# A change to a kernel

A Trainium2 kernel in Tile. Each change is traced through the code before it is run; then its result is given, and at the end why.

## The inputs

From the reference program:

~~~python
D_MODEL = 1024
BATCH = 1
SEQ = 2048
DEPTH = 1
N_MIXERS = 2
EPS = 1e-6
ATT_Q_HEADS = 16
ATT_KV_HEADS = 4
ATT_GROUP = ATT_Q_HEADS // ATT_KV_HEADS
ATT_HEAD_DIM = 64
WINDOW = 128
ATT_BLOCK = 128
REL_BUCKETS = 32
REL_MAX_DIST = 128
RET_HEADS = 4
RET_QK_DIM = D_MODEL // RET_HEADS
RET_V_DIM = 2 * RET_QK_DIM
RET_CHUNK = 128
ROPE_BASE = 10000.0
FFN_HIDDEN = -(-8 * D_MODEL // (3 * 256)) * 256
kernel_name = 'hybrid_swa_sink_retention_encoder'
_drawn_inputs = setup_inputs
def setup_inputs(seed: int = 0) -> dict:
    key = jax.random.key(seed)
    ks = jax.random.split(key, 20)
    D = D_MODEL
    n_att = (DEPTH + N_MIXERS - 1) // N_MIXERS
    n_ret = DEPTH // N_MIXERS
    f32 = jnp.float32
    def w(k, shape, fan_in, scale=1.0):
        return jax.random.normal(k, shape, f32) * (scale * fan_in ** -0.5)
    att_qkv_w = (ATT_Q_HEADS + 2 * ATT_KV_HEADS) * ATT_HEAD_DIM
    ret_in_w = 2 * RET_HEADS * RET_QK_DIM + 2 * RET_HEADS * RET_V_DIM
    gam = 1.0 - np.exp(np.linspace(math.log(1 / 32), math.log(1 / 512), RET_HEADS))
    base_logit = jnp.asarray(np.log(gam / (1.0 - gam)), f32)
    return {
        'x': jax.random.normal(ks[0], (BATCH, SEQ, D), f32),
        'c': jax.random.normal(ks[1], (BATCH, D), f32),
        'rel_bias': jax.random.normal(ks[2], (REL_BUCKETS, ATT_Q_HEADS), f32) * 0.5,
        'att_w_qkv': w(ks[3], (n_att, D, att_qkv_w), D),
        'att_w_o': w(ks[4], (n_att, ATT_Q_HEADS * ATT_HEAD_DIM, D), ATT_Q_HEADS * ATT_HEAD_DIM),
        'att_sink': jax.random.normal(ks[5], (n_att, ATT_Q_HEADS), f32),
        'ret_w_in': w(ks[6], (n_ret, D, ret_in_w), D),
        'ret_w_o': w(ks[7], (n_ret, RET_HEADS * RET_V_DIM, D), RET_HEADS * RET_V_DIM),
        'ret_decay_fwd': base_logit[None] + 0.1 * jax.random.normal(ks[8], (n_ret, RET_HEADS), f32),
        'ret_decay_bwd': base_logit[None] + 0.1 * jax.random.normal(ks[9], (n_ret, RET_HEADS), f32),
        'ada_w': w(ks[10], (DEPTH, D, 6 * D), D, 0.5),
        'ada_b': 0.02 * jax.random.normal(ks[11], (DEPTH, 6 * D), f32),
        'mix_norm_pre': 1.0 + 0.05 * jax.random.normal(ks[12], (DEPTH, D), f32),
        'mix_norm_post': 1.0 + 0.05 * jax.random.normal(ks[13], (DEPTH, D), f32),
        'ffn_norm_pre': 1.0 + 0.05 * jax.random.normal(ks[14], (DEPTH, D), f32),
        'ffn_norm_post': 1.0 + 0.05 * jax.random.normal(ks[15], (DEPTH, D), f32),
        'ffn_w_in': w(ks[16], (DEPTH, D, 2 * FFN_HIDDEN), D),
        'ffn_w_out': w(ks[17], (DEPTH, FFN_HIDDEN, D), FFN_HIDDEN),
    }
def setup_inputs(seed=0):
    import zlib
    import numpy as np
    out = dict(_drawn_inputs(seed))
    spreads = {}
    factors = {'att_sink': 8.0,
     'mix_norm_pre': 4.959,
     'mix_norm_post': 3.444,
     'ffn_norm_pre': 3.089,
     'ffn_norm_post': 4.093}
    for name, (base, spread) in spreads.items():
        noise = np.random.default_rng([zlib.crc32(name.encode()), seed]).standard_normal(out[name].shape)
        drawn = base * np.exp(spread * noise) if base else spread * noise
        out[name] = __import__('jax').numpy.asarray(drawn.astype(out[name].dtype))
    for name, factor in factors.items():
        out[name] = (out[name] * factor).astype(out[name].dtype)
    return out
~~~

## The kernel

This version passes the check below.

~~~python
from contextlib import ExitStack
import numpy as np
import concourse.bass as bass
import concourse.tile as tile
from concourse import mybir
from concourse._compat import with_exitstack
from concourse.masks import make_identity
F32 = mybir.dt.float32
F32R = mybir.dt.float32r
AF = mybir.ActivationFunctionType
ALU = mybir.AluOpType
PSUM = bass.MemoryType.PSUM
DRAM = bass.MemoryType.DRAM
P = 128
S = 2048
D = 1024
KT = D // P
CH = 512
NCH = S // CH
NB = S // P
JB = CH // P
HEADS = 16
KVH = 4
GRP = 4
DH = 64
WIN = 128
QKV_N = (HEADS + 2 * KVH) * DH
NQ = QKV_N // P
HID = 2816
HT = HID // P
PARTS = [3, 3, 3, 3, 3, 3, 2, 2]
HALF = 1024
CPH = HALF // CH
EPS = 1e-6
RLEN = 4 * P - 1
NBUCK = 32
NORD = [8, 9, 0, 1, 2, 3, 4, 10, 11, 5, 6, 7]
WAVE = 7
C1 = WAVE * P
C2 = QKV_N - C1
MM = 0.216
LAG = 2
FILL = 4.0
HOLD = 2
def f(ap):
    return ap.bitcast(F32)
def row(ap, n):
    return bass.AP(tensor=ap.tensor, offset=ap.offset, ap=[[0, P], [1, n]])
@with_exitstack
def encoder_layer(ctx, tc, a):
    nc = tc.nc
    out = a["out"]
    act, dve, pool, pe, sp = nc.scalar, nc.vector, nc.gpsimd, nc.tensor, nc.sync
    def open_pool(stack, name, bufs=1, side="left", space=None):
        kw = {"space": space} if space is not None else {"side": side}
        return stack.enter_context(tc.tile_pool(name=name, bufs=bufs, reuse_waits="tile", **kw) if space is not DRAM
                                   else tc.tile_pool(name=name, bufs=bufs, space=DRAM))
    const = open_pool(ctx, "const")
    dram = open_pool(ctx, "dram", space=DRAM)
    q_d = [[dram.tile([P, GRP, CH], F32, name=f"q_d{c}_{g}") for g in range(KVH)] for c in range(NCH)]
    k_d = [[dram.tile([P, 2, CH], F32, name=f"k_d{c}_{g}") for g in range(KVH)] for c in range(NCH)]
    v_d = [[dram.tile([P, JB, P], F32, name=f"v_d{c}_{g}") for g in range(KVH)] for c in range(NCH)]
    o_d = [[dram.tile([P, 2, 2, CH], F32, name=f"o_d{c}_{g}") for g in range(KVH)] for c in range(NCH)]
    x1_d = [dram.tile([P, KT, CH], F32, name=f"x1_d{c}") for c in range(NCH)]
    r2_d = [dram.tile([P, CH], F32, name=f"r2_d{c}") for c in range(NCH)]
    tab_d = dram.tile([HEADS, P, RLEN], F32, name="tab_d")
    mod = const.tile([P, 48], F32, name="mod")
    adab = const.tile([P, 48], F32, name="adab")
    gains = const.tile([P, 4, KT], F32, name="gains")
    nsink = const.tile([P, HEADS], F32, name="nsink")
    ones = const.tile([P, P], F32R, name="ones")
    ident = const.tile([P, P], F32, name="ident")
    epsc = const.tile([P, 1], F32, name="epsc")
    coef = const.tile([P, 4, KT], F32, name="coef")
    dve.memset(f(ones), 1.0 / D)
    dve.memset(epsc, EPS)
    make_identity(nc, ident)
    def rstd_of(pl, psp, ptag, acc, tag):
        hi = pl.tile([P, CH], F32R, tag="nhi", name=f"nhi{tag}")
        lo = pl.tile([P, CH], F32R, tag="nlo", name=f"nlo{tag}")
        dve.tensor_copy(hi, acc)
        dve.tensor_tensor(lo, acc, f(hi), ALU.subtract)
        ps = psp.tile([P, CH], F32, tag=ptag, name=f"nst{tag}")
        pe.matmul(ps, ones, hi, start=True, stop=False)
        pe.matmul(ps, ones, lo, start=False, stop=True)
        r = pl.tile([P, CH], F32, tag="nr", name=f"nr{tag}")
        t = pl.tile([P, CH], F32, tag="nsq", name=f"nt{tag}", bufs=2)
        act.activation(r, ps, AF.Ln, bias=epsc)
        act.activation(r, r, AF.Exp, scale=-0.5)
        act.activation(t, r, AF.Square)
        dve.scalar_tensor_tensor(t, ps, EPS, t, ALU.add, ALU.mult)
        dve.tensor_scalar(t, t, -0.5, 1.5, ALU.mult, ALU.add)
        dve.tensor_tensor(r, r, t, ALU.mult)
        return r
    def three(ps, w, h, first=False, last=False):
        pe.matmul(ps, w[0], h[0], start=first, stop=False)
        pe.matmul(ps, w[0], h[1], start=False, stop=False)
        pe.matmul(ps, w[1], h[0], start=False, stop=last)
    def split(hi, lo, src, eng):
        act.copy(hi, src)
        eng.tensor_tensor(lo, src, f(hi), ALU.subtract)
    com = ExitStack()
    xs = open_pool(com, "xs", 8)
    nrm = open_pool(com, "nrm")
    ev = open_pool(com, "ev", 2)
    hs = open_pool(com, "hs", 12)
    class Chunk:
        def __init__(self, c):
            self.c, self.hh = c, [None] * KT
            self.xt = [xs.tile([P, CH], F32, tag="x", name=f"x{c}_{k}") for k in range(KT)]
            for k in range(KT):
                sp.dma_start(self.xt[k], a["xT"][c, :, k, :])
        def squares(self, engs=(pool, dve)):
            c = self.c
            acc = nrm.tile([P, CH], F32, tag="nacc", name=f"nacc{c}")
            for k in range(KT):
                if k == 0:
                    act.activation(acc, self.xt[k], AF.Square)
                else:
                    sq = nrm.tile([P, CH], F32, tag="nsq", name=f"nsq{c}_{k}", bufs=2)
                    act.activation(sq, self.xt[k], AF.Square)
                    engs[k % 2].tensor_tensor(acc, acc, sq, ALU.add)
            self.acc = acc
        def norm(self, psp, ptag):
            self.r = rstd_of(nrm, psp, ptag, self.acc, f"a{self.c}")
        def h(self, k):
            xt, c = self.xt[k], self.c
            dve.tensor_tensor(xt, xt, self.r, ALU.mult)
            act.activation(xt, xt, AF.Identity, bias=mod[:, k:k + 1], scale=coef[:, 0, k:k + 1])
            hi = hs.tile([P, CH], F32R, tag="hi", name=f"hi{c}_{k}")
            lo = hs.tile([P, CH], F32R, tag="lo", name=f"lo{c}_{k}")
            split(hi, lo, xt, dve)
            self.hh[k] = (hi, lo)
    def evac(c, n, ps, psp, ptag):
        t = ev.tile([P, 2, CH], F32R, tag="e", name=f"e{c}_{n}")
        if n < KT:
            act.activation(t[:, 0], ps, AF.Copy, scale=DH ** -0.5)
            dve.scalar_tensor_tensor(t[:, 1], ps, DH ** -0.5, f(t[:, 0]), ALU.mult, ALU.subtract)
            for j in range(2):
                h = 2 * n + j
                dst = q_d[c][h // GRP].rearrange("(i d) h t -> d i h t", i=2)[:, :, h % GRP, :]
                sp.dma_start(dst, f(t[j * DH:(j + 1) * DH]))
        elif n < KT + 2:
            split(t[:, 0], t[:, 1], ps, dve)
            for j in range(2):
                for d in range(2):
                    sp.dma_start(k_d[c][2 * (n - KT) + j][d * DH:(d + 1) * DH], f(t[j * DH:(j + 1) * DH]))
        else:
            vt = ev.tile([P, CH], F32, tag="vt", name=f"vt{c}_{n}", bufs=1)
            act.copy(vt, ps)
            pv = psp.tile([P, CH], F32, tag=ptag, name=f"pvt{c}_{n}")
            for j in range(JB):
                pe.transpose(pv[:, j * P:(j + 1) * P], vt[:, j * P:(j + 1) * P], ident)
            t = t.rearrange("p a b -> p (a b)").rearrange("p (g j i d) -> p g j i d", g=2, j=JB, i=2)
            s = pv.rearrange("p (j g d) -> p g j d", j=JB, g=2)
            for g in range(2):
                act.copy(t[:, g, :, 0, :], s[:, g])
                dve.tensor_tensor(t[:, g, :, 1, :], s[:, g], f(t[:, g, :, 0, :]), ALU.subtract)
                sp.dma_start(v_d[c][2 * (n - KT - 2) + g], f(t[:, g].rearrange("p j i d -> p j (i d)")))
    with ExitStack() as pa:
        w1 = open_pool(pa, "w1", side="right")
        w2 = open_pool(pa, "w2", side="right")
        raws = open_pool(pa, "raws", 4, side="right")
        psA = open_pool(pa, "psA", 8, space=PSUM)
        ch0 = Chunk(0)
        cb = nrm.tile([P, D], F32, name="cb")
        sp.dma_start(cb, row(a["c"], D))
        sp.dma_start(adab, a["ada_b"])
        sp.dma_start(gains, a["gains"])
        act.activation(cb, cb, AF.Silu)
        tc.keep_in_program_order(act.preload_act_table_set("natural_log_exp_and_others"))
        def ada_tile(t, pl):
            w = pl.tile([P, D], F32, tag="raw", name=f"ada{t}")
            sp.dma_start(w, a["ada_w"][t])
            dve.tensor_tensor_reduce(w, w, cb, 1.0, adab[:, t:t + 1], ALU.mult, ALU.add, mod[:, t:t + 1])
        wres = {}
        def w_piece(k, i):
            pl, lo_c, n = ((w1, 0, C1), (w2, C1, C2))[i]
            w = raws.tile([P, D], F32, tag="raw", name=f"wqkv{k}_{i}")
            sp.dma_start(w[:, :n], a["w_qkv"][k, :, lo_c:lo_c + n])
            t = pl.tile([P, 2, n], F32R, name=f"w{i}_{k}")
            split(t[:, 0], t[:, 1], w[:, :n], pool)
            for j in range(n // P):
                wres[k, NORD[lo_c // P + j]] = (t[:, 0, j * P:(j + 1) * P], t[:, 1, j * P:(j + 1) * P])
            return t
        ch0.squares((dve, dve))
        ch0.norm(psA, "mm")
        pss = {n: psA.tile([P, CH], F32, tag="mm", name=f"psq0_{n}") for n in NORD[:WAVE]}
        pieces = {}
        for k in range(KT):
            ada_tile(8 + k, raws)
            ada_tile(k, raws)
            dve.scalar_tensor_tensor(coef[:, 0, k:k + 1], mod[:, 8 + k:9 + k], 1.0, gains[:, 0, k:k + 1],
                                     ALU.add, ALU.mult)
            pieces[k, 0] = w_piece(k, 0)
            ch0.h(k)
            for n in NORD[:WAVE]:
                three(pss[n], wres[k, n], ch0.hh[k], k == 0, k == KT - 1)
        for n in NORD[:WAVE]:
            evac(0, n, pss[n], psA, "mm")
        for k in range(KT):
            pieces[k, 1] = w_piece(k, 1)
        ch1 = Chunk(1)
        ch1.squares()
        def qkv_tile(ch, n):
            ps = psA.tile([P, CH], F32, tag="mm", name=f"psq{ch.c}_{n}")
            for k in range(KT):
                three(ps, wres[k, n], ch.hh[k], k == 0, k == KT - 1)
            evac(ch.c, n, ps, psA, "mm")
        for i, n in enumerate(NORD[WAVE:]):
            qkv_tile(ch0, n)
            if i == 1:
                ch1.norm(psA, "mm")
            if i >= 1:
                ch1.h(2 * i - 2)
                ch1.h(2 * i - 1)
        for i, n in enumerate(NORD):
            qkv_tile(ch1, n)
            if i == 0:
                ch2 = Chunk(2)
                ch2.squares()
            if i == 5:
                ch2.norm(psA, "mm")
            if 7 <= i < 11:
                ch2.h(2 * i - 14)
                ch2.h(2 * i - 13)
            if i == 0:
                sp.dma_start(nsink, row(a["sink"], HEADS))
                dve.tensor_scalar(nsink, nsink, -1.0, None, ALU.mult)
                rb = ev.tile([NBUCK + 1, HEADS], F32, tag="rb", name="rb", bufs=1)
                oh = raws.tile([P, D], F32, tag="raw", name="oh")[:NBUCK + 1, :RLEN]
                tb = nrm.tile([HEADS, CH], F32, tag="nacc", name="tb")[:, :RLEN]
                dve.memset(rb, 1.0)
                sp.dma_start(rb[:NBUCK], a["rel_bias"])
                sp.dma_start(oh, a["onehot"])
                pst = psA.tile([P, CH], F32, tag="mm", name="pst")
                pe.matmul(pst[:HEADS, :RLEN], rb, oh, start=True, stop=True)
                act.copy(tb, pst[:HEADS, :RLEN])
                sp.dma_start(tab_d, tb.rearrange("h (o r) -> h o r", o=1).to_broadcast([HEADS, P, RLEN]))
    att = ExitStack()
    qkv = open_pool(att, "qkv", 2, side="right")
    bp = open_pool(att, "bp", side="right")
    sm = open_pool(att, "sm", 4, side="right")
    pp = open_pool(att, "pp", LAG + 1, side="right")
    ptp = open_pool(att, "ptp", 4, side="right")
    ob = open_pool(att, "ob", 2, side="right")
    ws = open_pool(com, "ws", 2)
    ada_late = open_pool(com, "adal", 1)
    psF = open_pool(ctx, "psF", 2, space=PSUM)
    psS = open_pool(att, "psS", 3, space=PSUM)
    psT = open_pool(att, "psT", 2, space=PSUM)
    psV = open_pool(att, "psV", 1, space=PSUM)
    bias = {}
    def load_bias(g):
        bt = bp.tile([P, GRP, 3 * P], F32, name=f"bias{g}")
        t0 = tab_d[g * GRP:(g + 1) * GRP]
        sp.dma_start(bt, bass.AP(tensor=t0.tensor, offset=t0.offset + P - 1,
                                 ap=[[RLEN - 1, P], [P * RLEN, GRP], [1, 3 * P]]))
        bias[g] = bt
    loaded = {}
    def load_qkv(c, g):
        q = qkv.tile([P, GRP, CH], F32R, tag="q", name=f"q{c}_{g}")
        sp.dma_start(f(q), q_d[c][g])
        kk = qkv.tile([P, 2, 6 * P], F32R, tag="k", name=f"k{c}_{g}")
        v = qkv.tile([P, 6, P], F32R, tag="v", name=f"v{c}_{g}")
        if c > 0:
            sp.dma_start(f(kk[:, :, :P]), k_d[c - 1][g][:, :, CH - P:])
            sp.dma_start(f(v[:, 0]), v_d[c - 1][g][:, JB - 1])
        sp.dma_start(f(kk[:, :, P:P + CH]), k_d[c][g])
        sp.dma_start(f(v[:, 1:1 + JB]), v_d[c][g])
        if c < NCH - 1:
            sp.dma_start(f(kk[:, :, P + CH:]), k_d[c + 1][g][:, :, :P])
            sp.dma_start(f(v[:, 1 + JB]), v_d[c + 1][g][:, 0])
        loaded[c, g] = (q, kk, v)
    class Unit:
        def __init__(self, c, g, jb):
            self.c, self.g, self.jb = c, g, jb
            b = JB * c + jb
            self.j0 = 1 if b == 0 else 0
            self.j1 = 2 if b == NB - 1 else 3
            self.u = f"{b}_{g}"
            self.first = None
        def scores(self):
            g, jb, u, j0, j1 = self.g, self.jb, self.u, self.j0, self.j1
            n = (j1 - j0) * P
            q, kk, _ = loaded[self.c, g]
            pr = pp.tile([P, GRP, 3 * P + 1], F32, tag="pr", name=f"pr{u}")
            nm = sm.tile([P, GRP], F32, tag="nm", name=f"nm{u}")
            rs = sm.tile([P, GRP], F32, tag="rs", name=f"rs{u}")
            pool.tensor_scalar(pr[:, :, n], nsink[:, g * GRP:(g + 1) * GRP], 1.0, 1.0, ALU.mult, ALU.mult)
            for h in range(GRP):
                ps = psS.tile([P, CH], F32, tag="s", name=f"s{u}_{h}")
                for i in range(2):
                    m = pe.matmul(ps[:, :n], q[:, h, jb * P:(jb + 1) * P], kk[:, i, (jb + j0) * P:(jb + j1) * P],
                                  start=i == 0, stop=i == 1)
                    if h == i == 0:
                        self.first = m.ins
                hh = g * GRP + h
                dve.tensor_tensor_reduce(pr[:, h, :n], ps[:, :n], bias[g][:, h, j0 * P:j1 * P], -1.0,
                                         nsink[:, hh:hh + 1], ALU.add, ALU.min, nm[:, h:h + 1])
                act.activation(pr[:, h, :n + 1], pr[:, h, :n + 1], AF.Exp, bias=nm[:, h:h + 1], scale=-1.0,
                               accum_out=rs[:, h:h + 1])
            dve.reciprocal(rs, rs)
            for h in range(GRP):
                pool.tensor_scalar(pr[:, h, :n], pr[:, h, :n], rs[:, h:h + 1], 1.0, ALU.mult, ALU.mult)
            self.pr = pr
        def values(self):
            c, g, jb, u, j0, j1, pr = self.c, self.g, self.jb, self.u, self.j0, self.j1, self.pr
            v = loaded[c, g][2]
            po = psV.tile([P, CH], F32, tag="o", name=f"o{u}")
            for jj in range(j1 - j0):
                pt = psT.tile([P, CH], F32, tag="t", name=f"t{u}_{jj}")
                for h in range(GRP):
                    pe.transpose(pt[:, h * P:(h + 1) * P], pr[:, h, jj * P:(jj + 1) * P], ident)
                phi = ptp.tile([P, CH], F32R, tag="phi", name=f"phi{u}_{jj}")
                plo = ptp.tile([P, CH], F32R, tag="plo", name=f"plo{u}_{jj}")
                split(phi, plo, pt, dve)
                vv = v[:, jb + j0 + jj, :]
                pe.matmul(po, vv, phi, start=jj == 0, stop=False)
                pe.matmul(po, vv, plo, start=False, stop=jj == j1 - j0 - 1)
            low = ob.tile([DH, CH], F32, tag="low", name=f"low{u}")
            of = ob.tile([P, 2, P], F32, tag="of", name=f"of{u}")
            o2 = ob.tile([P, 2, 2, P], F32R, tag="o2", name=f"o2{u}")
            act.copy(low, po[DH:, :])
            lv = low.rearrange("p (t e q) -> p t e q", e=2, q=P)
            pv = po[:DH, :].rearrange("p (t e q) -> p t e q", e=2, q=P)
            for e in range(2):
                dve.tensor_tensor(of[e * DH:(e + 1) * DH], pv[:, :, e, :], lv[:, :, e, :], ALU.add)
            pool.tensor_scalar(o2[:, 0], of, 1.0, 1.0, ALU.mult, ALU.mult)
            pool.tensor_tensor(o2[:, 1], of, f(o2[:, 0]), ALU.subtract)
            sp.dma_start(o_d[c][g][:, :, :, jb * P:(jb + 1) * P], f(o2))
    def fill_qkv(ch, nxt):
        for i, n in enumerate([8, 9, 10, 11] + list(range(8))):
            raw = ws.tile([P, KT, P], F32, tag="raw", name=f"wsr{ch.c}_{n}")
            ni = NORD.index(n)
            sp.dma_start(raw, a["w_qkv"][:, :, ni * P:(ni + 1) * P].rearrange("k p c -> p k c"))
            w = ws.tile([P, 2, KT, P], F32R, tag="w", name=f"ws{ch.c}_{n}")
            split(w[:, 0], w[:, 1], raw, pool)
            ps = psF.tile([P, CH], F32, tag="mm", name=f"psq{ch.c}_{n}")
            for k in range(KT):
                if ch.hh[k] is None:
                    ch.h(k)
                three(ps, (w[:, 0, k], w[:, 1, k]), ch.hh[k], k == 0, k == KT - 1)
                yield 3 * MM
            evac(ch.c, n, ps, psF, "mm")
            if nxt is not None:
                if i == 0:
                    nxt = nxt()
                elif i == 1:
                    nxt.squares()
                elif i == 6:
                    nxt.norm(psF, "mm")
                elif i >= 8:
                    nxt.h(2 * i - 16)
                    nxt.h(2 * i - 15)
    class OProj:
        def __init__(self, c):
            self.c = c
        def fill(self, prev=None, hold=None):
            c = self.c
            o = []
            for g in range(KVH):
                t = op.tile([P, 2, 2, CH], F32R, tag="o", name=f"ol{c}_{g}")
                sp.dma_start(f(t), o_d[c][g])
                o.append(t)
            acc = yp.tile([P, CH], F32, tag="nacc", name=f"yacc{c}", bufs=2)
            self.acc, self.ys = acc, []
            for n in range(KT):
                raw = wop.tile([P, KT, P], F32, tag="raw", name=f"wor{c}_{n}")
                sp.dma_start(raw, a["w_o"][n])
                w = wop.tile([P, 2, KT, P], F32R, tag="w", name=f"wo{c}_{n}")
                split(w[:, 0], w[:, 1], raw, (pool, dve)[n % 2])
                ps = psF.tile([P, CH], F32, tag="mm", name=f"py{c}_{n}")
                for k in range(KT):
                    t = o[k // 2]
                    with ExitStack() as st:
                        while hold is not None and n >= KT - HOLD and hold() is None:
                            yield None
                        if hold is not None and n >= KT - HOLD and k == 0:
                            st.enter_context(tc.issue_after(hold()))
                        three(ps, (w[:, 0, k], w[:, 1, k]), (t[:, 0, k % 2], t[:, 1, k % 2]), k == 0, k == KT - 1)
                    yield 3 * MM
                y = yp.tile([P, CH], F32, tag="y", name=f"y{c}_{n}", bufs=11)
                act.copy(y, ps)
                self.ys.append(y)
                if n == 0:
                    act.activation(acc, ps, AF.Square)
                else:
                    sq = yp.tile([P, CH], F32, tag="nsq", name=f"ysq{c}_{n}", bufs=2)
                    act.activation(sq, ps, AF.Square)
                    pool.tensor_tensor(acc, acc, sq, ALU.add)
                if prev is not None:
                    prev.finish(n)
            self.o = None
        def finish(self, step):
            c = self.c
            if step == 0:
                self.r = rstd_of(yp, psF, "mm", self.acc, f"o{c}")
            elif 1 <= step < 5:
                if step == 1:
                    self.acc = yp.tile([P, CH], F32, tag="nacc", name=f"xacc{c}", bufs=2)
                acc = self.acc
                for k in (2 * step - 2, 2 * step - 1):
                    xr = yp.tile([P, CH], F32, tag="xr", name=f"xr{c}_{k}", bufs=3)
                    sp.dma_start(xr, a["xT"][c, :, k, :])
                    y = self.ys[k]
                    dve.tensor_tensor(y, y, self.r, ALU.mult)
                    dve.scalar_tensor_tensor(xr, y, coef[:, 1, k:k + 1], xr, ALU.mult, ALU.add)
                    sp.dma_start(x1_d[c][:, k, :], xr)
                    if k == 0:
                        act.activation(acc, xr, AF.Square)
                    else:
                        sq = yp.tile([P, CH], F32, tag="nsq", name=f"xsq{c}_{k}", bufs=2)
                        act.activation(sq, xr, AF.Square)
                        pool.tensor_tensor(acc, acc, sq, ALU.add)
            elif step == 6:
                sp.dma_start(r2_d[c], rstd_of(yp, psF, "mm", self.acc, f"x{c}"))
    def fillers_qkv():
        box = {}
        def third():
            box[3] = Chunk(3)
            return box[3]
        yield from fill_qkv(ch2, third)
        yield from fill_qkv(box[3], None)
    def fillers_o():
        prev = None
        for c in range(NCH - 1):
            oproj[c] = OProj(c)
            yield from oproj[c].fill(prev, (lambda: units[-1].first) if c == NCH - 2 else None)
            prev = oproj[c]
    oproj = {}
    class Budget:
        def __init__(self, gen):
            self.gen, self.due = gen, 0.0
        def pull(self, t):
            self.due += t
            while self.gen is not None and self.due > 0:
                try:
                    t = next(self.gen)
                    if t is None:
                        self.due = 0.0
                        return
                    self.due -= t
                except StopIteration:
                    self.gen = None
        def drain(self):
            self.pull(1e9)
    units = [Unit(c, g, jb) for c in range(NCH) for g in range(KVH) for jb in range(JB)]
    half = len(units) // 2
    fill = Budget(fillers_qkv())
    load_qkv(0, 0)
    load_bias(0)
    for g in range(1, KVH):
        load_bias(g)
    oend = ExitStack()
    op = wop = yp = None
    for i, un in enumerate(units):
        if i == half:
            fill.drain()
            dve.tensor_tensor(coef[:, 1, :], mod[:, 16:24], gains[:, 1, :], ALU.mult)
            dve.scalar_tensor_tensor(coef[:, 2, :], mod[:, 32:40], 1.0, gains[:, 2, :], ALU.add, ALU.mult)
            dve.tensor_tensor(coef[:, 3, :], mod[:, 40:48], gains[:, 3, :], ALU.mult)
            com.close()
            wop = open_pool(oend, "wop", 2)
            op = open_pool(oend, "op", 6)
            yp = open_pool(oend, "yp")
            fill = Budget(fillers_o())
        un.scores()
        if un.jb == 0 and i + JB < len(units):
            nx = units[i + JB]
            load_qkv(nx.c, nx.g)
        if i < half:
            ada_tile(16 + i, ada_late)
        if i >= LAG:
            units[i - LAG].values()
        fill.pull(FILL)
    for un in units[-LAG:]:
        un.values()
    fill.drain()
    att.close()
    ffn = ExitStack()
    h2 = open_pool(ffn, "h2", 16, side="right")
    xf = open_pool(ffn, "xf", 4, side="right")
    wi = open_pool(ffn, "wi", 3, side="right")
    psI = open_pool(ffn, "psI", 4, space=PSUM)
    psY = open_pool(ffn, "psY", 2, space=PSUM)
    def build_h(c):
        hh = []
        r = xf.tile([P, CH], F32, tag="r", name=f"fr{c}", bufs=1)
        sp.dma_start(r, r2_d[c])
        for k in range(KT):
            xt = xf.tile([P, CH], F32, tag="x", name=f"fx{c}_{k}")
            sp.dma_start(xt, x1_d[c][:, k, :])
            dve.tensor_tensor(xt, xt, r, ALU.mult)
            act.activation(xt, xt, AF.Identity, bias=mod[:, 24 + k:25 + k], scale=coef[:, 2, k:k + 1])
            hi = h2.tile([P, CH], F32R, tag="hi", name=f"fhi{c}_{k}")
            lo = h2.tile([P, CH], F32R, tag="lo", name=f"flo{c}_{k}")
            split(hi, lo, xt, dve)
            hh.append((hi, lo))
        return hh
    last_o = OProj(NCH - 1)
    gen = last_o.fill(oproj[NCH - 2])
    for _ in range(12):
        next(gen)
    hh = [build_h(c) for c in range(CPH)]
    for _ in gen:
        pass
    for step in range(KT):
        last_o.finish(step)
    oend.close()
    tp = open_pool(ffn, "tp", 1)
    gp = open_pool(ffn, "gp", 7)
    wo = open_pool(ffn, "wo", 4)
    nrm = open_pool(ffn, "nrm3")
    yp = open_pool(ffn, "y3", 16)
    def load_in(half, t):
        raw = wi.tile([P, KT, P], F32, tag="raw", name=f"wir{half}_{t}", bufs=2)
        sp.dma_start(raw, a["w_in"][t])
        wh = wi.tile([P, KT, P], F32R, tag="wh", name=f"wih{half}_{t}")
        wl = wi.tile([P, KT, P], F32R, tag="wl", name=f"wil{half}_{t}")
        split(wh, wl, raw, dve)
        return wh, wl
    def in_pair(half, t, hh):
        wa = load_in(half, t)
        wb = load_in(half, HT + t)
        gs = []
        for c in range(CPH):
            pab = []
            for w, nm in ((wa, "a"), (wb, "b")):
                ps = psI.tile([P, CH], F32, tag="in", name=f"p{nm}{half}_{t}_{c}")
                for k in range(KT):
                    three(ps, (w[0][:, k, :], w[1][:, k, :]), hh[c][k], k == 0, k == KT - 1)
                pab.append(ps)
            sl = tp.tile([P, CH], F32, tag="sl", name=f"sl{half}_{t}_{c}")
            act.activation(sl, pab[0], AF.Silu)
            dve.tensor_tensor(sl, sl, pab[1], ALU.mult)
            gh = gp.tile([P, CH], F32R, tag="gh", name=f"gh{half}_{t}_{c}")
            gl = gp.tile([P, CH], F32R, tag="gl", name=f"gl{half}_{t}_{c}")
            split(gh, gl, sl, dve)
            gs.append((gh, gl))
        return gs
    def load_out(half, t):
        raw = wo.tile([P, D], F32, tag="raw", name=f"wur{half}_{t}", bufs=1)
        sp.dma_start(raw, a["w_out"][t])
        wh = wo.tile([P, D], F32R, tag="wh", name=f"wuh{half}_{t}")
        wl = wo.tile([P, D], F32R, tag="wl", name=f"wul{half}_{t}")
        split(wh, wl, raw, dve)
        return wh, wl
    def out_part(half, pi, ts_, gs, y):
        w = [load_out(half, t) for t in ts_]
        for c in range(CPH):
            for n in range(KT):
                ps = psY.tile([P, CH], F32, tag="y", name=f"pz{half}_{pi}_{c}_{n}")
                for i in range(len(ts_)):
                    cols = slice(n * P, (n + 1) * P)
                    three(ps, (w[i][0][:, cols], w[i][1][:, cols]), gs[i][c], i == 0, i == len(ts_) - 1)
                if pi == 0:
                    yt = yp.tile([P, CH], F32, tag="y", name=f"yf{half}_{c}_{n}")
                    act.copy(yt, ps)
                    y[c][n] = yt
                else:
                    dve.tensor_tensor(y[c][n], y[c][n], ps, ALU.add)
            if pi == len(PARTS) - 1:
                finish(half, c, y[c])
    def finish(half, c, y):
        cc = half * CPH + c
        acc = nrm.tile([P, CH], F32, tag="nacc", name=f"zacc{cc}")
        for k in range(KT):
            if k == 0:
                act.activation(acc, y[k], AF.Square)
            else:
                sq = nrm.tile([P, CH], F32, tag="nsq", name=f"zsq{cc}_{k}", bufs=2)
                act.activation(sq, y[k], AF.Square)
                (dve if k % 2 else pool).tensor_tensor(acc, acc, sq, ALU.add)
        r = rstd_of(nrm, psF, "mm", acc, f"z{cc}")
        for k in range(KT):
            xr = xf.tile([P, CH], F32, tag="x", name=f"zx{cc}_{k}")
            sp.dma_start(xr, x1_d[cc][:, k, :])
            dve.tensor_tensor(y[k], y[k], r, ALU.mult)
            dve.scalar_tensor_tensor(xr, y[k], coef[:, 3, k:k + 1], xr, ALU.mult, ALU.add)
            sp.dma_start(out[cc, :, k, :], xr)
    pend = None
    for hf in range(S // HALF):
        if hf:
            hh = [build_h(hf * CPH + c) for c in range(CPH)]
        y = [[None] * KT for _ in range(CPH)]
        t = 0
        for pi, np_ in enumerate(PARTS):
            ts_ = list(range(t, t + np_))
            t += np_
            gs = []
            for i, tt in enumerate(ts_):
                gs.append(in_pair(hf, tt, hh))
                if i == 0 and pend is not None:
                    out_part(*pend)
                    pend = None
            pend = (hf, pi, ts_, gs, y)
    out_part(*pend)
    ffn.close()
def _bucket(n):
    for lim, b in ((8, n), (12, 8), (16, 9), (23, 10), (32, 11), (46, 12), (64, 13), (91, 14)):
        if n < lim:
            return b
    return 15
def _onehot():
    t = np.zeros((NBUCK + 1, RLEN), np.float32)
    for i in range(RLEN):
        rel = i - (2 * P - 1)
        t[_bucket(abs(rel)) + (NBUCK // 2 if rel > 0 else 0), i] = 1.0
        if abs(rel) > WIN:
            t[NBUCK, i] = -1e30
    return t
def kernel(x, c, rel_bias, att_w_qkv, att_w_o, att_sink, ret_w_in, ret_w_o, ret_decay_fwd, ret_decay_bwd,
           ada_w, ada_b, mix_norm_pre, mix_norm_post, ffn_norm_pre, ffn_norm_post, ffn_w_in, ffn_w_out):
    import concourse.bacc as _bacc
    from concourse.bass_utils import run_bass_kernel_spmd as _run
    def tiles(w):
        w = np.asarray(w)
        return w.reshape(w.shape[0] // P, P, w.shape[1] // P, P).transpose(2, 1, 0, 3)
    def cols(v):
        return np.asarray(v).reshape(-1, P).T
    arrays = {
        "xT": np.asarray(x)[0].reshape(NCH, CH, KT, P).transpose(0, 3, 2, 1),
        "c": np.asarray(c),
        "rel_bias": np.asarray(rel_bias),
        "onehot": _onehot(),
        "sink": np.asarray(att_sink),
        "w_qkv": np.asarray(att_w_qkv)[0].reshape(KT, P, NQ, P)[:, :, NORD].reshape(KT, P, QKV_N),
        "w_o": tiles(att_w_o[0]),
        "ada_w": np.asarray(ada_w)[0].T.reshape(6 * KT, P, D),
        "ada_b": cols(ada_b[0]),
        "gains": np.stack([cols(v[0]) for v in (mix_norm_pre, mix_norm_post, ffn_norm_pre, ffn_norm_post)], axis=1),
        "w_in": tiles(ffn_w_in[0]),
        "w_out": np.asarray(ffn_w_out)[0].reshape(HT, P, D),
    }
    arrays = {k: np.ascontiguousarray(v) for k, v in arrays.items()}
    nc = _bacc.Bacc("TRN2", target_bir_lowering=False, num_devices=1, dynamic_dma_scratch_size=1024)
    aps = {k: nc.dram_tensor(k, v.shape, F32, kind="ExternalInput").ap() for k, v in arrays.items()}
    aps["out"] = nc.dram_tensor("out", (NCH, P, KT, CH), F32, kind="ExternalOutput").ap()
    with tile.TileContext(nc, schedule_with_timeline_sim=True) as tc:
        encoder_layer(tc, aps)
    r = _run(nc, [arrays], core_ids=[0])
    o = r.results[0]["out"]
    return np.ascontiguousarray(o.transpose(0, 3, 2, 1)).reshape(1, S, D)
~~~

## The check

Each version is built for the chip and then run in the instruction-level simulator with its race detector on. The run must end, and the outputs must be finite and agree with the reference within bounds. A version can fail by a data race, a semaphore race, a deadlock, NaN or inf, wrong values, a read of memory that it has not written, or a refusal by the build. The simulator fills memory that was never written with NaN and refuses most reads of bytes that still belong to an earlier tile. Tile gives a tile its slot at its first write; tiles of one tag take their slots in the order in which the code first writes them, while other ready work may be reordered; a deadlock over slots is found when the kernel is built.

## Change 1, to the kernel above

~~~diff
--- before.py
+++ after.py
@@ -28,7 +28,6 @@
 NQ = QKV_N // P
 HID = 2816
 HT = HID // P
-PARTS = [3, 3, 3, 3, 3, 3, 2, 2]
 HALF = 1024
 CPH = HALF // CH
 EPS = 1e-6
@@ -40,8 +39,8 @@
 C2 = QKV_N - C1
 MM = 0.216
 LAG = 2
-FILL = 4.0
-HOLD = 2
+FILL = (4.0, 4.0)
+HOLD = 4
 def f(ap):
     return ap.bitcast(F32)
 def row(ap, n):
@@ -62,6 +61,7 @@
     v_d = [[dram.tile([P, JB, P], F32, name=f"v_d{c}_{g}") for g in range(KVH)] for c in range(NCH)]
     o_d = [[dram.tile([P, 2, 2, CH], F32, name=f"o_d{c}_{g}") for g in range(KVH)] for c in range(NCH)]
     x1_d = [dram.tile([P, KT, CH], F32, name=f"x1_d{c}") for c in range(NCH)]
+    g_d = [[dram.tile([P, CH], F32, name=f"g_d{c}_{t}") for t in range(HT)] for c in range(NCH)]
     r2_d = [dram.tile([P, CH], F32, name=f"r2_d{c}") for c in range(NCH)]
     tab_d = dram.tile([HEADS, P, RLEN], F32, name="tab_d")
     mod = const.tile([P, 48], F32, name="mod")
@@ -76,15 +76,16 @@
     dve.memset(epsc, EPS)
     make_identity(nc, ident)
     def rstd_of(pl, psp, ptag, acc, tag):
-        hi = pl.tile([P, CH], F32R, tag="nhi", name=f"nhi{tag}")
-        lo = pl.tile([P, CH], F32R, tag="nlo", name=f"nlo{tag}")
+        n = acc.shape[1]
+        hi = pl.tile([P, CH], F32R, tag="nhi", name=f"nhi{tag}")[:, :n]
+        lo = pl.tile([P, CH], F32R, tag="nlo", name=f"nlo{tag}")[:, :n]
         dve.tensor_copy(hi, acc)
         dve.tensor_tensor(lo, acc, f(hi), ALU.subtract)
-        ps = psp.tile([P, CH], F32, tag=ptag, name=f"nst{tag}")
+        ps = psp.tile([P, CH], F32, tag=ptag, name=f"nst{tag}")[:, :n]
         pe.matmul(ps, ones, hi, start=True, stop=False)
         pe.matmul(ps, ones, lo, start=False, stop=True)
-        r = pl.tile([P, CH], F32, tag="nr", name=f"nr{tag}")
-        t = pl.tile([P, CH], F32, tag="nsq", name=f"nt{tag}", bufs=2)
+        r = pl.tile([P, CH], F32, tag="nr", name=f"nr{tag}")[:, :n]
+        t = pl.tile([P, CH], F32, tag="nsq", name=f"nt{tag}", bufs=2)[:, :n]
         act.activation(r, ps, AF.Ln, bias=epsc)
         act.activation(r, r, AF.Exp, scale=-0.5)
         act.activation(t, r, AF.Square)
@@ -100,10 +101,10 @@
         act.copy(hi, src)
         eng.tensor_tensor(lo, src, f(hi), ALU.subtract)
     com = ExitStack()
+    hs = open_pool(com, "hs", 12)
+    ev = open_pool(com, "ev", 2)
+    nrm = open_pool(com, "nrm")
     xs = open_pool(com, "xs", 8)
-    nrm = open_pool(com, "nrm")
-    ev = open_pool(com, "ev", 2)
-    hs = open_pool(com, "hs", 12)
     class Chunk:
         def __init__(self, c):
             self.c, self.hh = c, [None] * KT
@@ -461,9 +462,9 @@
             dve.scalar_tensor_tensor(coef[:, 2, :], mod[:, 32:40], 1.0, gains[:, 2, :], ALU.add, ALU.mult)
             dve.tensor_tensor(coef[:, 3, :], mod[:, 40:48], gains[:, 3, :], ALU.mult)
             com.close()
+            yp = open_pool(oend, "yp")
             wop = open_pool(oend, "wop", 2)
             op = open_pool(oend, "op", 6)
-            yp = open_pool(oend, "yp")
             fill = Budget(fillers_o())
         un.scores()
         if un.jb == 0 and i + JB < len(units):
@@ -473,130 +474,215 @@
             ada_tile(16 + i, ada_late)
         if i >= LAG:
             units[i - LAG].values()
-        fill.pull(FILL)
+        fill.pull(FILL[i >= half])
     for un in units[-LAG:]:
         un.values()
     fill.drain()
     att.close()
-    ffn = ExitStack()
-    h2 = open_pool(ffn, "h2", 16, side="right")
-    xf = open_pool(ffn, "xf", 4, side="right")
-    wi = open_pool(ffn, "wi", 3, side="right")
-    psI = open_pool(ffn, "psI", 4, space=PSUM)
-    psY = open_pool(ffn, "psY", 2, space=PSUM)
-    def build_h(c):
-        hh = []
-        r = xf.tile([P, CH], F32, tag="r", name=f"fr{c}", bufs=1)
-        sp.dma_start(r, r2_d[c])
-        for k in range(KT):
-            xt = xf.tile([P, CH], F32, tag="x", name=f"fx{c}_{k}")
-            sp.dma_start(xt, x1_d[c][:, k, :])
-            dve.tensor_tensor(xt, xt, r, ALU.mult)
-            act.activation(xt, xt, AF.Identity, bias=mod[:, 24 + k:25 + k], scale=coef[:, 2, k:k + 1])
-            hi = h2.tile([P, CH], F32R, tag="hi", name=f"fhi{c}_{k}")
-            lo = h2.tile([P, CH], F32R, tag="lo", name=f"flo{c}_{k}")
-            split(hi, lo, xt, dve)
-            hh.append((hi, lo))
-        return hh
     last_o = OProj(NCH - 1)
-    gen = last_o.fill(oproj[NCH - 2])
-    for _ in range(12):
-        next(gen)
-    hh = [build_h(c) for c in range(CPH)]
-    for _ in gen:
+    for _ in last_o.fill(oproj[NCH - 2]):
         pass
     for step in range(KT):
         last_o.finish(step)
+    ffn = ExitStack()
+    hA = open_pool(ffn, "hA", KT // 2, side="right")
+    tmp = open_pool(ffn, "tmp", 10, side="right")
+    wi = [open_pool(ffn, "wi0", side="right"), None]
     oend.close()
-    tp = open_pool(ffn, "tp", 1)
-    gp = open_pool(ffn, "gp", 7)
-    wo = open_pool(ffn, "wo", 4)
-    nrm = open_pool(ffn, "nrm3")
-    yp = open_pool(ffn, "y3", 16)
-    def load_in(half, t):
-        raw = wi.tile([P, KT, P], F32, tag="raw", name=f"wir{half}_{t}", bufs=2)
-        sp.dma_start(raw, a["w_in"][t])
-        wh = wi.tile([P, KT, P], F32R, tag="wh", name=f"wih{half}_{t}")
-        wl = wi.tile([P, KT, P], F32R, tag="wl", name=f"wil{half}_{t}")
-        split(wh, wl, raw, dve)
-        return wh, wl
-    def in_pair(half, t, hh):
-        wa = load_in(half, t)
-        wb = load_in(half, HT + t)
-        gs = []
-        for c in range(CPH):
-            pab = []
-            for w, nm in ((wa, "a"), (wb, "b")):
-                ps = psI.tile([P, CH], F32, tag="in", name=f"p{nm}{half}_{t}_{c}")
-                for k in range(KT):
-                    three(ps, (w[0][:, k, :], w[1][:, k, :]), hh[c][k], k == 0, k == KT - 1)
-                pab.append(ps)
-            sl = tp.tile([P, CH], F32, tag="sl", name=f"sl{half}_{t}_{c}")
-            act.activation(sl, pab[0], AF.Silu)
-            dve.tensor_tensor(sl, sl, pab[1], ALU.mult)
-            gh = gp.tile([P, CH], F32R, tag="gh", name=f"gh{half}_{t}_{c}")
-            gl = gp.tile([P, CH], F32R, tag="gl", name=f"gl{half}_{t}_{c}")
-            split(gh, gl, sl, dve)
-            gs.append((gh, gl))
-        return gs
-    def load_out(half, t):
-        raw = wo.tile([P, D], F32, tag="raw", name=f"wur{half}_{t}", bufs=1)
-        sp.dma_start(raw, a["w_out"][t])
-        wh = wo.tile([P, D], F32R, tag="wh", name=f"wuh{half}_{t}")
-        wl = wo.tile([P, D], F32R, tag="wl", name=f"wul{half}_{t}")
-        split(wh, wl, raw, dve)
-        return wh, wl
-    def out_part(half, pi, ts_, gs, y):
-        w = [load_out(half, t) for t in ts_]
-        for c in range(CPH):
-            for n in range(KT):
-                ps = psY.tile([P, CH], F32, tag="y", name=f"pz{half}_{pi}_{c}_{n}")
-                for i in range(len(ts_)):
-                    cols = slice(n * P, (n + 1) * P)
-                    three(ps, (w[i][0][:, cols], w[i][1][:, cols]), gs[i][c], i == 0, i == len(ts_) - 1)
-                if pi == 0:
-                    yt = yp.tile([P, CH], F32, tag="y", name=f"yf{half}_{c}_{n}")
-                    act.copy(yt, ps)
-                    y[c][n] = yt
-                else:
-                    dve.tensor_tensor(y[c][n], y[c][n], ps, ALU.add)
-            if pi == len(PARTS) - 1:
-                finish(half, c, y[c])
-    def finish(half, c, y):
-        cc = half * CPH + c
-        acc = nrm.tile([P, CH], F32, tag="nacc", name=f"zacc{cc}")
-        for k in range(KT):
-            if k == 0:
-                act.activation(acc, y[k], AF.Square)
+    hB = open_pool(ffn, "hB", KT // 2, side="right")
+    wi[1] = open_pool(ffn, "wi1")
+    psC = open_pool(ffn, "psC", 6, space=PSUM)
+    K2 = KT // 2
+    def temp(name):
+        return tmp.tile([P, CH], F32, tag="t", name=name)
+    class Half:
+        def __init__(self, hf):
+            self.hf, self.ops = hf, {n: [None] * K2 for n in ("b11", "t2", "b21", "t3", "t1", "t4", "b22")}
+            self.r = []
+            for j in range(CPH):
+                r = tmp.tile([P, CH], F32, tag="r", name=f"fr{hf}_{j}", bufs=2)
+                sp.dma_start(r, r2_d[hf * CPH + j])
+                self.r.append(r)
+        def base(self, k, j, st):
+            c = self.hf * CPH + j
+            xt = temp(f"fx{c}_{k}_{st}")
+            sp.dma_start(xt, x1_d[c][:, k, :])
+            pool.tensor_tensor(xt, xt, self.r[j], ALU.mult)
+            act.activation(xt, xt, AF.Identity, bias=mod[:, 24 + k:25 + k], scale=coef[:, 2, k:k + 1])
+            return xt
+        def put(self, name, k, src):
+            t = (hA if name in ("b11", "t2") else hB).tile([P, 2, CH], F32R, tag=name, name=f"h{name}{self.hf}_{k}")
+            split(t[:, 0], t[:, 1], src, dve)
+            self.ops[name][k] = (t[:, 0], t[:, 1])
+        def t12(self, k, st, b11, b12, b22):
+            t1 = temp(f"ft1{self.hf}_{k}_{st}")
+            t2 = temp(f"ft2{self.hf}_{k}_{st}")
+            dve.tensor_tensor(t1, b12, b11, ALU.subtract)
+            dve.tensor_tensor(t2, b22, t1, ALU.subtract)
+            return t1, t2
+        def first(self, k):
+            b11, b12, b22 = self.base(k, 0, 0), self.base(k, 1, 0), self.base(K2 + k, 1, 0)
+            self.put("b11", k, b11)
+            self.put("t2", k, self.t12(k, 0, b11, b12, b22)[1])
+        def second(self, k):
+            b11, b12 = self.base(k, 0, 1), self.base(k, 1, 1)
+            b21, b22 = self.base(K2 + k, 0, 1), self.base(K2 + k, 1, 1)
+            self.put("b21", k, b21)
+            t1, t2 = self.t12(k, 1, b11, b12, b22)
+            t3 = temp(f"ft3{self.hf}_{k}")
+            dve.tensor_tensor(t3, b22, b12, ALU.subtract)
+            self.put("t3", k, t3)
+            self.put("t1", k, t1)
+            t4 = temp(f"ft4{self.hf}_{k}")
+            dve.tensor_tensor(t4, b21, t2, ALU.subtract)
+            self.put("t4", k, t4)
+            self.put("b22", k, b22)
+    class Hidden:
+        STEPS = (("a11", "b11"), ("s2", "t2"), ("a12", "b21"), ("s3", "t3"), ("s1", "t1"), ("a22", "t4"), ("s4", "b22"))
+        def __init__(self, half, t):
+            self.half, self.t, self.u = half, t, f"{half.hf}_{t}"
+            pl = wi[t % 2]
+            raw = pl.tile([P, 2, KT * P], F32, tag="raw", name=f"wir{self.u}")
+            sp.dma_start(raw[:, 0], a["w_in"][t].rearrange("p k c -> p (k c)"))
+            sp.dma_start(raw[:, 1], a["w_in"][HT + t].rearrange("p k c -> p (k c)"))
+            kc = K2 * P
+            a11, a12, a21, a22 = raw[:, 0, :kc], raw[:, 0, kc:], raw[:, 1, :kc], raw[:, 1, kc:]
+            sm_ = {n: pl.tile([P, kc], F32, tag=n, name=f"{n}_{self.u}") for n in ("s1", "s2", "s4")}
+            sm_["s3"] = a21
+            pool.tensor_tensor(sm_["s1"], a21, a22, ALU.add)
+            pool.tensor_tensor(sm_["s2"], sm_["s1"], a11, ALU.subtract)
+            pool.tensor_tensor(sm_["s3"], a11, a21, ALU.subtract)
+            pool.tensor_tensor(sm_["s4"], a12, sm_["s2"], ALU.subtract)
+            src = dict(sm_, a11=a11, a12=a12, a22=a22)
+            self.w = {}
+            for n, _ in self.STEPS:
+                w = pl.tile([P, 2, K2, P], F32R, tag="w", bufs=7, name=f"w{n}_{self.u}")
+                split(w[:, 0].rearrange("p k c -> p (k c)"), w[:, 1].rearrange("p k c -> p (k c)"), src[n], dve)
+                self.w[n] = w
+        def step(self, i):
+            an, bn = self.STEPS[i]
+            w, h, u = self.w[an], self.half.ops[bn], self.u
+            ps = psC.tile([P, CH], F32, tag="p", name=f"pc{i}_{u}")
+            for k in range(K2):
+                three(ps, (w[:, 0, k], w[:, 1, k]), h[k], k == 0, k == K2 - 1)
+            if i == 0:
+                self.p1 = temp(f"p1_{u}")
+                act.copy(self.p1, ps)
+            elif i == 1:
+                self.u2 = temp(f"u2_{u}")
+                dve.tensor_tensor(self.u2, ps, self.p1, ALU.add)
+            elif i == 2:
+                self.a0 = temp(f"a0_{u}")
+                dve.tensor_tensor(self.a0, ps, self.p1, ALU.add)
+                act.activation(self.a0, self.a0, AF.Silu)
+            elif i == 3:
+                self.u3 = temp(f"u3_{u}")
+                dve.tensor_tensor(self.u3, ps, self.u2, ALU.add)
+            elif i == 4:
+                dve.tensor_tensor(self.u2, ps, self.u2, ALU.add)
+                self.b1 = temp(f"b1_{u}")
+                dve.tensor_tensor(self.b1, ps, self.u3, ALU.add)
+            elif i == 5:
+                dve.tensor_tensor(self.u3, ps, self.u3, ALU.add)
+                self.gate(0, self.a0, self.u3)
             else:
-                sq = nrm.tile([P, CH], F32, tag="nsq", name=f"zsq{cc}_{k}", bufs=2)
-                act.activation(sq, y[k], AF.Square)
-                (dve if k % 2 else pool).tensor_tensor(acc, acc, sq, ALU.add)
-        r = rstd_of(nrm, psF, "mm", acc, f"z{cc}")
-        for k in range(KT):
-            xr = xf.tile([P, CH], F32, tag="x", name=f"zx{cc}_{k}")
-            sp.dma_start(xr, x1_d[cc][:, k, :])
-            dve.tensor_tensor(y[k], y[k], r, ALU.mult)
-            dve.scalar_tensor_tensor(xr, y[k], coef[:, 3, k:k + 1], xr, ALU.mult, ALU.add)
-            sp.dma_start(out[cc, :, k, :], xr)
-    pend = None
+                dve.tensor_tensor(self.u2, ps, self.u2, ALU.add)
+                act.activation(self.u2, self.u2, AF.Silu)
+                self.gate(1, self.u2, self.b1)
+        def gate(self, j, sa, b):
+            pool.tensor_tensor(sa, sa, b, ALU.mult)
+            sp.dma_start(g_d[self.half.hf * CPH + j][self.t], sa)
+    half = Half(0)
+    for k in range(K2):
+        half.first(k)
+    for k in range(K2):
+        half.second(k)
     for hf in range(S // HALF):
-        if hf:
-            hh = [build_h(hf * CPH + c) for c in range(CPH)]
-        y = [[None] * KT for _ in range(CPH)]
-        t = 0
-        for pi, np_ in enumerate(PARTS):
-            ts_ = list(range(t, t + np_))
-            t += np_
-            gs = []
-            for i, tt in enumerate(ts_):
-                gs.append(in_pair(hf, tt, hh))
-                if i == 0 and pend is not None:
-                    out_part(*pend)
-                    pend = None
-            pend = (hf, pi, ts_, gs, y)
-    out_part(*pend)
+        for t in range(HT - 2):
+            hid = Hidden(half, t)
+            for i in range(7):
+                hid.step(i)
+        pair = [Hidden(half, t) for t in range(HT - 2, HT)]
+        nxt = Half(hf + 1) if hf + 1 < S // HALF else None
+        for i in range(7):
+            for hid in pair:
+                hid.step(i)
+            if nxt is not None and 1 <= i < 1 + K2:
+                nxt.first(i - 1)
+        if nxt is not None:
+            for k in range(K2):
+                nxt.second(k)
+        half = nxt
     ffn.close()
+    gp = open_pool(ctx, "gp", 28, side="right")
+    gr = open_pool(ctx, "gr", 3, side="right")
+    wo = open_pool(ctx, "wo")
+    yp = open_pool(ctx, "y3")
+    psY = open_pool(ctx, "psY", 4, space=PSUM)
+    H2 = HT // 2
+    def load_g(c, t):
+        raw = gr.tile([P, CH], F32, tag="raw", name=f"gr{c}_{t}")
+        sp.dma_start(raw, g_d[c][t])
+        g = gp.tile([P, 2, CH], F32R, tag="g", name=f"g{c}_{t}")
+        split(g[:, 0], g[:, 1], raw, dve)
+        return g
+    def load_out(c, n):
+        ws_ = []
+        for i in range(2):
+            raw = wo.tile([P, H2 * P], F32, tag="raw", bufs=2, name=f"wur{c}_{n}_{i}")
+            sp.dma_start(raw, a["w_out"][n, :, i * H2:(i + 1) * H2].rearrange("p k c -> p (k c)"))
+            w = wo.tile([P, 2, H2, P], F32R, tag="w", bufs=3, name=f"wu{c}_{n}_{i}")
+            split(w[:, 0].rearrange("p k c -> p (k c)"), w[:, 1].rearrange("p k c -> p (k c)"), raw, (dve, pool)[i])
+            ws_.append(w)
+        return ws_
+    class Out:
+        def __init__(self, c):
+            self.c, self.ys = c, []
+            self.g = [load_g(c, t) for t in range(HT)]
+            self.acc = yp.tile([P, CH], F32, tag="nacc", name=f"zacc{c}", bufs=2)
+        def tile(self, n, parts=1):
+            c = self.c
+            w = load_out(c, n)
+            y = yp.tile([P, CH], F32, tag="y", name=f"z{c}_{n}", bufs=11)
+            self.ys.append(y)
+            sq = self.acc
+            if n:
+                sq = yp.tile([P, CH], F32, tag="nsq", name=f"zsq{c}_{n}", bufs=2)
+            for p in range(parts):
+                cols = slice(p * CH // parts, (p + 1) * CH // parts)
+                ps = psY.tile([P, CH], F32, tag="y", name=f"pz{c}_{n}_{p}")[:, :CH // parts]
+                for t in range(HT):
+                    wt, gt = w[t // H2], self.g[t]
+                    three(ps, (wt[:, 0, t % H2], wt[:, 1, t % H2]), (gt[:, 0, cols], gt[:, 1, cols]), t == 0, t == HT - 1)
+                act.activation(sq[:, cols], ps, AF.Square)
+                act.copy(y[:, cols], ps)
+                if n:
+                    dve.tensor_tensor(self.acc[:, cols], self.acc[:, cols], sq[:, cols], ALU.add)
+                if parts > 1:
+                    self.norm(cols)
+                    for k in range(KT):
+                        self.residual(k, cols, (pool, dve)[k % 3 > 0])
+        def norm(self, cols=slice(0, CH)):
+            self.r = rstd_of(yp, psF, "mm", self.acc[:, cols], f"z{self.c}_{cols.start}")
+        def residual(self, k, cols=slice(0, CH), eng=dve):
+            c, y = self.c, self.ys[k]
+            xr = yp.tile([P, CH], F32, tag="xr", name=f"zx{c}_{k}_{cols.start}", bufs=8)
+            sp.dma_start(xr[:, cols], x1_d[c][:, k, cols])
+            eng.tensor_tensor(y[:, cols], y[:, cols], self.r, ALU.mult)
+            dve.scalar_tensor_tensor(xr[:, cols], y[:, cols], coef[:, 3, k:k + 1], xr[:, cols], ALU.mult, ALU.add)
+            (sp, act)[k % 2].dma_start(out[c, :, k, cols], xr[:, cols])
+    prev = None
+    for c in range(NCH):
+        o = Out(c)
+        for n in range(KT):
+            o.tile(n, 2 if c == NCH - 1 and n == KT - 1 else 1)
+            if prev is not None:
+                if n == 0:
+                    prev.norm()
+                elif n < 5:
+                    prev.residual(2 * n - 2)
+                    prev.residual(2 * n - 1)
+        prev = o
 def _bucket(n):
     for lim, b in ((8, n), (12, 8), (16, 9), (23, 10), (32, 11), (46, 12), (64, 13), (91, 14)):
         if n < lim:
@@ -631,7 +717,7 @@
         "ada_b": cols(ada_b[0]),
         "gains": np.stack([cols(v[0]) for v in (mix_norm_pre, mix_norm_post, ffn_norm_pre, ffn_norm_post)], axis=1),
         "w_in": tiles(ffn_w_in[0]),
-        "w_out": np.asarray(ffn_w_out)[0].reshape(HT, P, D),
+        "w_out": tiles(ffn_w_out[0]),
     }
     arrays = {k: np.ascontiguousarray(v) for k, v in arrays.items()}
     nc = _bacc.Bacc("TRN2", target_bir_lowering=False, num_devices=1, dynamic_dma_scratch_size=1024)
~~~

### Trace

1. The diff, hunk by hunk.
 - `PARTS` goes, `FILL` becomes a pair, and `HOLD` goes from 2 to 4.
 - DRAM tiles `g_d[c][t]` are added: 4 × 22, each [128,512].
 - `rstd_of` works on `n` columns.
 - The `com` pools and the `oend` pools open in another order.
 - The FFN input half becomes `Half`/`Hidden` with pools hA, hB, tmp, wi0, wi1 and psC (6 banks).
 - The FFN output half becomes `Out` with pools gp, gr, wo, y3 and psY (4 banks), reading `g_d`.
 - `w_out` is packed by `tiles`.

2. Names. `PARTS` has no remaining use. `FILL[i >= half]` is read while `half` is still the integer 32; `half = Half(0)` comes later. The closures over `yp` in `OProj` finish before `yp` is rebound.

3. `HOLD`. For c = 2, `fill` yields None from n = 4 until `units[-1].first` is set. Each pull then sets `due = 0.0` and returns. Unit 63 sets `first` in `scores()` before the pull at i = 63, and `fill.drain()` finishes the rest. Could chunk 2 read `o_d[2]` before it is written? A chunk costs 8×8×0.648 = 41.5, about 10.4 pulls. Chunk 2 begins near i = 53, and the values of unit 47 are emitted at i = 49. Closed.

4. `rstd_of`. Full-width callers get `n` = 512. The last `Out` passes 256 columns; ps, hi, lo, r and t are all cut to 256. Closed.

5. SBUF in the FFN input phase, in bytes.
 - hA: 2 tags × 4 × 4096 = 32768. hB: 5 × 4 × 4096 = 81920. tmp: 10×2048 + 2×2048 = 24576.
 - Each wi: raw 8192 + three sums 6144 + w 7×4096 = 43008; two make 86016.
 - Sum 225280. const is 192+192+128+64+512+512+32+128 = 1760. Total 227040.
 - The Trainium skill gives 229376 active bytes per partition; with a 1024-byte scratch, about 228,200 remain.
 - The attention phase, for comparison: left 16384+16384+10304+49152+24576+4096 = 120896. Right 34816+24576+256+18528+16384+10240 = 104800. With const: 227456, which is more than 227040. It fits.

6. Transition. hA, tmp and wi0 (100352) open on the right while `oend` (24+48+42 KiB = 116736) is on the left: 217088 plus const fits. `oend.close()` precedes hB and wi1. The output phase: gp 112 + gr 6 + wo 44 + y3 52 = 214 KiB plus const, fits. Each side closes in reverse order.

7. PSUM: psF 2 + psC 6 = 8 banks. Later psF 2 + psY 4 = 6. Each accumulation group owns its tile, so no `first_mm` clears another group's bits, the hazard the Trainium skill's PSUM page describes.

8. Algebra, with rows of A = (gate tile, value tile) and columns of B = chunk j. s1=a21+a22, s2=s1−a11, s3=a11−a21, s4=a12−s2; t1=b12−b11, t2=b22−t1, t3=b22−b12, t4=b21−t2.
 - Step 0: p1 = a11·b11. Step 1: u2 = s2·t2+p1. Step 2: a0 = a12·b21+p1 = c11.
 - Step 3: u3 = u2+s3·t3. Step 4: u2 += s1·t1 and b1 = u3+s1·t1 = c22.
 - Step 5: u3 += a22·t4. In Winograd's form c21 = u3 − a22(t2−b21), so the sign agrees.
 - Step 6: u2 += s4·b22 = c12.
 - `gate(0, a0, u3)` is silu(c11)·c21 and `gate(1, u2, b1)` is silu(c12)·c22. Both are right.

9. `sm_["s3"] = a21` overwrites a21. Its only other reader is s1, written earlier on pool; Tile tracks that access. s2 reads s1 and not a21. Closed.

10. B blocks: `base(k,0)`, `base(k,1)`, `base(K2+k,0)` and `base(K2+k,1)` match b11, b12, b21 and b22. The modulation columns 24..31 and `coef[:, 2]` are indexed by the true k.

11. Operand reuse across halves. `nxt.first(0)` follows step 1 of both hids, so b11 (step 0) and t2 (step 1) have been read in program order. `second` follows step 6 and rewrites hB. `r` has 2 slots; Half(0)'s readers ended in its `second`. Closed.

12. Can the ten `t` slots in tmp deadlock? In the last pair, after i = 4, the live tiles are u2, a0, u3, b1 for two hids: 8. `first(3)` writes b11 and b12 into the last two slots; b22 then waits. b12 cannot be freed before t1, which follows b22 in the tag's order. So slots must come from the eight.
 - Steps 5 and 6 free them. Their lines write `self.u3`, `self.u2` and `sa` in place and open no tmp tile. Their matmuls read t4 and b22 of the old half and take psC slots only.
 - Nothing they need depends on `first(3)`, and other ready work may pass a blocked write. The slots come free.

13. A recheck of i = 3: live are u2, a0, u3 ×2 = 6. `first(2)` needs b11, b12, b22, t1 = 4, and t2 takes a slot freed by t1's subtraction. Ten of ten. This relies on a free pool rather than a strict ring, and slots do come from the free pool. `second` needs at most 8, with no hid temps that stay held. Closed.

14. wi. Hidden(t) takes all 7 `w` slots of `wi[t % 2]`; Hidden(t+2) waits for matmuls traced earlier. Pair 20/21 uses different pools. t = 0 of the next half reuses wi0 after t = 20. No cycle.

15. Engines. Every new pool instruction (`base`, sums, `gate`, `residual`, the wo split) has only SBUF operands. DVE adds take one PSUM input. Two-input DVE operands all start at partition 0, so no quadrant mismatch. `act.dma_start` is a plain HWDGE copy.

16. `g_d`: every c = 2hf+j and every t 0..21 is written by `gate` before `load_g`; Tile tracks the DRAM tiles.

17. Output weights. `tiles(ffn_w_out[0])` is [8,128,22,128], with a["w_out"][n] indexed p, k, c. Halves of 11 match `w[t // H2]`, `t % H2`. In `w`, 3 slots: w(n+1,1) waits for w(n,0), read in earlier matmuls. In gp, 22 of 28: the next chunk waits for earlier reads only.

18. y3. 8 old y plus up to 3 new fit 11, with two released per n from 1. In the split last tile, `sq` holds one nsq slot and `t` of `rstd_of` the other, freed before part 1. `nr` has one slot and its readers, the eight residuals of part 0, precede part 1. All eight ys exist, and columns 0:256 and 256:512 are each normed and stored. Chunks 0 to 2 are stored through `prev.residual`, 2n−2 and 2n−1 for n = 1..4, covering 0..7.

19. Tile names: "s1_0_0" is produced by both a score tile and a `Hidden` sum. Repeated names look routine; nothing printed makes this a refusal.

20. Weighing. No fault was established. The riskiest place is the tmp demand during `nxt.first(3)`, closed by steps 5 and 6 allocating nothing in tmp. Next are the SBUF total (about 1,200 bytes spare) and the repeated name. Winograd adds some rounding, but hi/lo splitting keeps both parts. The forecast is a pass.

Verdict before the run: it passes the check (chance of passing: 88 in 100).

### Result

The version passed the check.

## Why change 1 passed

A near version produced NaN or inf:

~~~text
NonfiniteError: k_d3_0_88 has 32768 nan elements, 100%
~~~

From that version to this one (the hunks that bear on the fault; 4 others are left out):

~~~diff
--- before.py
+++ after.py
@@ -40,5 +40,5 @@
 MM = 0.216
 LAG = 2
-FILL = 2.0
+FILL = (4.0, 4.0)
 HOLD = 4
 def f(ap):
@@ -475,5 +475,5 @@
         if i >= LAG:
             units[i - LAG].values()
-        fill.pull(FILL)
+        fill.pull(FILL[i >= half])
     for un in units[-LAG:]:
         un.values()
~~~

The place easiest to break is the pace of the QKV fillers, which `FILL[i >= half]` holds at 4.0. `load_qkv(2, 0)` is traced at i = 28, before that turn's `fill.pull` and before the `fill.drain()` at i = 32. It reads `k_d[c + 1][g][:, :, :P]`, which chunk 3's tile n = 8 writes, and `v_d[3][0]`, which n = 10 writes.

Each yield costs 3 × 0.216 = 0.648. Chunk 2 takes 96 yields. `k_d3_0` is written after yield 104 and `v_d3_0` after yield 120. At 4.0, 28 pulls give 112, or 173 yields, so both are written in time.

The near version has `FILL = 2.0`. Its 28 pulls give 56, or 87 yields, so no QKV tile of chunk 3 has begun. The read precedes its write in the traced code, and Tile has no earlier write to order it after. The message names `k_d3_0` with 32768 NaN elements, which is 128 × 2 × 128, the size of that slice.

The deciding rule comes from the code (trace order against yield counts) and the check's NaN fill. The four hunks left out are not printed here, so what they change cannot be judged from this page; the pace alone accounts for the message. The other risk, tmp slots in `nxt.first(3)`, is closed because steps 5 and 6 open no tmp tile.

On a chip. No chip run of this version is shown, and a pass in the simulator leaves that open.

The trace in hindsight. The forecast was right. The trace's reasons were incomplete: step 3 tested the fillers only against `o_d`, and step 2 only asked which `half` the index `FILL[i >= half]` reads. No step compared `fillers_qkv` with `load_qkv(2, 0)` at i = 28, where the near version failed. Step 12 decided the hardest new risk: 8 live tiles plus 4 wanted against 10 slots, freed by the gates of steps 5 and 6. It rested on ready work passing a blocked write, which the pass bears out. The sums of steps 5 and 6 recount exactly (227040 of about 228,200, about 1,200 spare). Step 19 rested on a guess about repeated names; the pass settles that `s1_0_0` is not refused.

To carry over. When a change touches the pace of interleaved generator work, count the yields done before each load that reads the generator's DRAM output, including the look-ahead load of the next chunk's neighbour, and compare with the yield after which the write is traced.
